# A change to a kernel

A Trainium2 kernel in Tile for eight cores. Each change is traced through the code before it is run; then its result is given, and at the end why.

## The inputs

From the reference program:

~~~python
D_MODEL = 1024
BATCH = 1
SEQ = 512
DEPTH = 1
GRID_W = 64
CTX_LEN = 256
N_MOD = 6
NORM_EPS = 1e-6
FOURIER_GROUPS = 4
FOURIER_GROUP_DIM = 64
FOURIER_WIDTH = FOURIER_GROUPS * FOURIER_GROUP_DIM
DIFF_HEADS = 6
DIFF_HEAD_DIM = 64
DIFF_VALUE_DIM = 2 * DIFF_HEAD_DIM
DIFF_QK_WIDTH = DIFF_HEADS * 2 * DIFF_HEAD_DIM
DIFF_V_WIDTH = DIFF_HEADS * DIFF_VALUE_DIM
IN_WIDTH = FOURIER_WIDTH + 2 * DIFF_QK_WIDTH + DIFF_V_WIDTH
MIX_WIDTH = FOURIER_WIDTH + DIFF_V_WIDTH
QUERY_BLOCK = 128
ROPE_BASE = 10000.0
ROPE_AXIS_DIM = DIFF_HEAD_DIM // 2
N_EXPERTS = 64
TOP_K = 8
N_EXPERT_GROUPS = 8
TOP_K_GROUPS = 4
D_EXPERT = 256
ROUTED_SCALE = 2.5
EXPERT_BLOCK = 128
kernel_name = "hybrid_fourier_diffattn_moe_dit"
_drawn_inputs = setup_float32
def setup_float32(seed: int = 0) -> dict:
    key = jax.random.key(0)
    ks = jax.random.split(key, 26)
    def nrm(k, shape, scale):
        return jax.random.normal(k, shape, jnp.float32) * scale
    def gain(k, shape):
        return 1.0 + 0.1 * jax.random.normal(k, shape, jnp.float32)
    d = D_MODEL
    return {
        "x": nrm(ks[0], (BATCH, SEQ, d), 1.0),
        "c": nrm(ks[1], (BATCH, d), 1.0),
        "ctx": nrm(ks[2], (BATCH, CTX_LEN, d), 1.0),
        "c_ctx": nrm(ks[3], (d,), 1.0),
        "w_mod": nrm(ks[4], (DEPTH, d, N_MOD * d), d ** -0.5),
        "b_mod": nrm(ks[5], (DEPTH, N_MOD * d), 0.02),
        "g_attn_pre": gain(ks[6], (DEPTH, d)),
        "g_attn_post": gain(ks[7], (DEPTH, d)),
        "w_in": nrm(ks[8], (DEPTH, d, IN_WIDTH), d ** -0.5),
        "w_fourier": nrm(ks[9], (DEPTH, FOURIER_GROUPS, FOURIER_GROUP_DIM, FOURIER_GROUP_DIM), FOURIER_GROUP_DIM ** -0.5),
        "lambda_q1": nrm(ks[10], (DEPTH, DIFF_HEAD_DIM), 0.1),
        "lambda_k1": nrm(ks[11], (DEPTH, DIFF_HEAD_DIM), 0.1),
        "lambda_q2": nrm(ks[12], (DEPTH, DIFF_HEAD_DIM), 0.1),
        "lambda_k2": nrm(ks[13], (DEPTH, DIFF_HEAD_DIM), 0.1),
        "g_subln": gain(ks[14], (DEPTH, DIFF_VALUE_DIM)),
        "w_out": nrm(ks[15], (DEPTH, MIX_WIDTH, d), MIX_WIDTH ** -0.5),
        "g_ffn_pre": gain(ks[16], (DEPTH, d)),
        "g_ffn_post": gain(ks[17], (DEPTH, d)),
        "w_router": nrm(ks[18], (DEPTH, d, N_EXPERTS), d ** -0.5),
        "router_bias": nrm(ks[19], (DEPTH, N_EXPERTS), 0.01),
        "w_gate": nrm(ks[20], (DEPTH, N_EXPERTS, d, D_EXPERT), d ** -0.5),
        "w_up": nrm(ks[21], (DEPTH, N_EXPERTS, d, D_EXPERT), d ** -0.5),
        "w_down": nrm(ks[22], (DEPTH, N_EXPERTS, D_EXPERT, d), D_EXPERT ** -0.5),
        "ws_gate": nrm(ks[23], (DEPTH, d, D_EXPERT), d ** -0.5),
        "ws_up": nrm(ks[24], (DEPTH, d, D_EXPERT), d ** -0.5),
        "ws_down": nrm(ks[25], (DEPTH, D_EXPERT, d), D_EXPERT ** -0.5),
    }
def setup_float32(seed=0):
    import zlib
    import numpy as np
    out = dict(_drawn_inputs(seed))
    spreads = {}
    factors = {}
    for name, (base, spread) in spreads.items():
        noise = np.random.default_rng([zlib.crc32(name.encode()), seed]).standard_normal(out[name].shape)
        drawn = base * np.exp(spread * noise) if base else spread * noise
        out[name] = jnp.asarray(drawn.astype(out[name].dtype))
    for name, factor in factors.items():
        out[name] = (out[name] * factor).astype(out[name].dtype)
    return out
def setup_inputs():
    return {k: jnp.asarray(v).astype(jnp.bfloat16) for k, v in setup_float32(0).items()}
~~~

## The kernel

This version passes the check below. Parts that the changes do not touch are left out, as marked.

~~~python
import numpy as np
from concourse import bass, mybir
F32 = mybir.dt.float32
F16 = mybir.dt.float16
BF = mybir.dt.bfloat16
AL = mybir.AluOpType
AF = mybir.ActivationFunctionType
AX = mybir.AxisListType
ALL = ("core_a", "core_b", "hbm")
G8 = [list(range(8))]
EPS = 1e-6
X = 3
TIERS = (3, 8, 24)
XT = 24
NB = 8 + X
def input_shard_spec():
    return {
        "c": (None, ALL),
        "c_ctx": (ALL,),
        "w_mod": (None, ALL, None),
        "x": (None, ALL, None),
        "ctx": (None, ALL, None),
    }
def _tables():
# ... lines 25 to 32 left out
    row, col = np.repeat(np.arange(8), 64), np.tile(np.arange(64), 8)
# ... lines 34 to 64 left out
def kernel(tc, ins, outs):
# ... lines 66 to 78 left out
    ds = bass.ds
    def mm(o, l, r, start, stop):
        return nc.tensor.matmul(o, l, r, start=start, stop=stop, skip_group_check=True)
    from contextlib import ExitStack
    with ExitStack() as es:
        P = es.enter_context(tc.sbuf_pool(name="keep", bufs=1))
        mrecv = P.tile([128, 8, 32], F32, name="mrecv")
        mrecv2 = P.tile([128, 8, 32], F32, name="mrecv2")
        xrecv = P.tile([128, 8, 64], F16, name="xrecv")
        hall = nc.dram_tensor("hall", [640, 1088], BF)
        wall = P.tile([64, 8, 64], F16, name="wall")
        yrecv = P.tile([128, 2, 8, 512], BF, name="yrecv")
        yd = [nc.dram_tensor(f"yd{i}", [640, 1024], BF) for i in range(2)]
        orecv = P.tile([128, 8, 512], BF, name="orecv")
        wg = P.tile([128, 8, 2, 8, 256], BF, name="wg")
# ... lines 94 to 99 left out
        def bcast(dst, src, i, **kw):
            inc = cc.remote_dma_broadcast_einops(dst, src, remote_sem=sem[i], **kw)
            cc.wait_inc(sem[i], inc, acquire=[dst])
        es1 = ExitStack()
        S1 = es1.enter_context(tc.sbuf_pool(name="s1", bufs=1))
        wd = P.tile([128, 8, 2, 1024], BF, name="wd")
        over2 = wd[:].rearrange("p e f d -> p (e f d)")
        cT = P.tile([128, 2], BF, name="cT")
        wmod = over2[:, 0:6144]
        xo = over[0:96, 4608:5632]
        consts = S1.tile([128, 1280], F16, name="consts")
# ... lines 111 to 114 left out
        vr = S1.tile([81, 128], BF, name="vr")
        lamt = S1.tile([128, 4, 64], BF, name="lamt")
        wi = over2[:, 6144:10240].rearrange("p (i k c) -> p i k c", i=4, k=8)
        rank = S1.tile([128, 2], F32, name="rank")
        wf = S1.tile([64, 2, 64], BF, name="wf")
        cs64 = S1.tile([64, 128], F16, name="cs64")
        dft = over[:, 12288:16384].bitcast(F16).rearrange("p (c t n) -> p c t n", c=2, t=4)
        wr = P.tile([128, 8, 64], BF, name="wr")
        rb = P.tile([64, 64], BF, name="rb")
        esel = P.tile([64, 8, 128], F16, name="esel")
        wo = S1.tile([128, 8, 1024], BF, name="wo")
        last, depth = [], [4]
        def bulk(o, i):
            d = nc.sync.dma_start(out=o, in_=i)
            if len(last) >= 4:
                tc.add_manual_dep(d.ins, last[-depth[0]].ins.name, mybir.DependencyInfo(
                    mybir.DependencyClass.Sync, mybir.DependencyReason.DATA), reason="pace bulk loads")
            last.append(d)
            return d
        def small(o, i):
            nc.gpsimd.dma_start(out=o, in_=i)
# ... lines 136 to 146 left out
        kc = P.tile([128, 196], F16, name="kc")
# ... lines 148 to 150 left out
        ones = P.tile([128, 128], BF, name="ones")
        nc.gpsimd.memset(ones[:], 1.0)
        identb = P.tile([128, 128], BF, name="identb")
        nc.vector.tensor_copy(identb[:], ident)
        four = over[:, 5632:6144].bitcast(F16)
        b2 = S1.tile([128, 256], F16, name="b2")
        epst = P.tile([128, 1], F32, name="epst")
        nc.gpsimd.memset(epst[:], EPS)
        nc.scalar.preload_act_table_set("natural_log_exp_and_others")
        def after(d, p, sync=True):
            tc.add_manual_dep(d.ins, p.ins.name, mybir.DependencyInfo(
                mybir.DependencyClass.Sync if sync else mybir.DependencyClass.NoSync, mybir.DependencyReason.DATA), reason="order")
        def table(name, prior):
            after(nc.scalar.preload_act_table_set(name), prior, False)
        def sigm(dst, src):
            e_ = nc.scalar.activation(dst, src, AF.Exp, scale=-1.0)
            nc.vector.tensor_scalar(dst, dst, 1.0e30, 1.0, AL.min, AL.add)
            nc.vector.reciprocal(dst, dst)
            return e_
        def powm(dst, src, mean_n):
            nc.scalar.activation(dst, src, AF.Ln, scale=1.0 / mean_n, bias=epst[:])
            nc.scalar.activation(dst, dst, AF.Exp, scale=-0.5)
        modx = P.tile([128, 48], F32, name="modx")
        modc = P.tile([128, 16], F32, name="modc")
        vcol = P.tile([128, 81], F32, name="vcol")
        ax = P.tile([128, 8], F32, name="ax")
        ac = P.tile([128, 8], F32, name="ac")
        gm2 = P.tile([128, 8], F32, name="gm2")
        a2 = P.tile([128, 8], F32, name="a2")
        gm5 = P.tile([128, 8], F32, name="gm5")
        gsub = P.tile([128, 1], F32, name="gsub")
        xT = P.tile([128, 8, 64], F32, name="xT")
        lam = P.tile([128, 1], F32, name="lam")
        gmb = P.tile([128, 512], F16, name="gmb")
        x1t = P.tile([128, 512], F16, name="x1t")
        sel64 = P.tile([128, 128], F32, name="sel64")
        send = S1.tile([128, 512], F16, name="send")
        with tc.psum_pool(name="ps1", bufs=1) as PS, tc.sbuf_pool(name="w1", bufs=1) as W:
            th = W.tile([128, 2], F32, name="th")
            sigm(th[:], cT[:])
            sl16 = P.tile([128, 2], F16, name="sl16")
            nc.vector.tensor_tensor(sl16[:], th[:], cT[:], AL.mult)
            pm = PS.tile([128, 512], F32, name="pm", tag="m", bufs=2)
            for j in range(16):
                mm(pm[:, 2 * j:2 * j + 2], wmod[:, j * 128:(j + 1) * 128], sl16[:], True, True)
            msend = S1.tile([128, 32], F32, name="msend")
# ... lines 197 to 210 left out
            ss = W.tile([96, 1], F32, name="ss")
            nc.scalar.activation(xn[:], xo[:], AF.Square, accum_out=ss[:])
            rs = W.tile([96, 1], F32, name="rs")
# ... lines 214 to 216 left out
            pt = PS.tile([128, 8, 128], F16, name="pt", tag="t", bufs=1)
            for k in range(8):
                nc.tensor.transpose(pt[:, k, 0:96], xn[:, k * 128:(k + 1) * 128], ident[0:96, 0:96])
            hs = W.tile([128, 8, 96], F16, name="hs")
# ... lines 221 to 233 left out
            def load_wg(t, e):
                for i, nm in enumerate(["w_gate", "w_up"]):
                    for h in range(2):
                        bulk(t[:, e, i, 4 * h:4 * h + 4], ins[nm][0, ds(pid + e * 8, 1), 512 * h:512 * h + 512, :].rearrange("a (k p) f -> p (a k) f", p=128))
            def load_wd(t, e):
                for h in range(2):
                    bulk(t[:, e, h], ins["w_down"][0, ds(pid + e * 8, 1), 128 * h:128 * h + 128, :].rearrange("a p d -> p (a d)"))
            for e in range(4):
                load_wg(wg, e)
            wselt = P.tile([128, 8, 64], F16, name="wselt")
            nc.sync.dma_start(out=wselt[:].rearrange("p j e -> p (j e)"), in_=d_wsel[ds(pid, 1), :].rearrange("a c -> (a c)").partition_broadcast(128))
            bcast(hT, hs[:], 12, repeat="R p k t -> S p R k t")
            iotaX = P.tile([64, XT], F32, name="iotaX")
            nc.gpsimd.iota(iotaX[:], [[1, XT]], base=0, channel_multiplier=0, allow_small_or_imprecise_dtypes=True)
            slotp = P.tile([128, 8 + XT], F32, name="slotp")
            nc.gpsimd.iota(slotp[:, 0:8], [[0, 8]], base=1, channel_multiplier=1, allow_small_or_imprecise_dtypes=True)
            nc.gpsimd.iota(slotp[:, 8:8 + XT], [[128, XT]], base=129, channel_multiplier=1, allow_small_or_imprecise_dtypes=True)
            prow = P.tile([128, 1], F32, name="prow")
            nc.gpsimd.iota(prow[:], [[0, 1]], base=0, channel_multiplier=1, allow_small_or_imprecise_dtypes=True)
            zero = P.tile([128, 1088], BF, name="zero")
# ... lines 254 to 263 left out
            pv = PS.tile([128, 1024], BF, name="pv", tag="m", bufs=2)
            nc.tensor.transpose(pv[:, 0:81], vr[:], identb[0:81, 0:81])
            nc.vector.tensor_copy(vcol[:], pv[:, 0:81])
            pxo = PS.tile([128, 8, 128], BF, name="pxo", tag="t", bufs=1)
# ... lines 268 to 270 left out
            wrm = PS.tile([128, 1024], F32, name="wrm", tag="s", bufs=2)
            for k in range(16):
                mm(wrm[:, 0:512], ident, hs[:].rearrange("p k t -> p (k t)")[:, 0:512], True, True)
            ms = W.tile([128, 16, 2], F32, name="ms")
# ... lines 275 to 286 left out
            def hx(k):
                return hT[:, :, k, 0:64]
            def p8(t):
                return t.rearrange("p (r t) -> p r t", r=8)
            KT = over2[:, 10240:11008].bitcast(F16)
            QT = over2[:, 11008:11520].bitcast(F16)
            V = over2[:, 11520:12288].bitcast(F16).rearrange("p (a d) -> p a d", a=6)
            for wi_i, dst in ((0, QT), (1, KT)):
                pq = PS.tile([128, 512], F32, name="pq", tag="m", bufs=2)
                for k in range(8):
                    mm(p8(pq[:]), wi[:, wi_i, k, :], hx(k), k == 0, k == 7)
                qs = W.tile([128, 512], F16, name="qs")
                nc.scalar.activation(qs[:], pq[:], AF.Copy, scale=0.125 if wi_i == 0 else 1.0)
                pp = PS.tile([128, 1024], F32, name="pp", tag="s", bufs=2)
                mm(pp[:, 0:512], perm, qs[:], True, True)
                t1 = W.tile([128, 512], F16, name="t1")
                nc.vector.tensor_tensor(t1[:], qs[:], cosT, AL.mult)
                t2 = W.tile([128, 512], F16, name="t2")
                nc.vector.tensor_tensor(t2[:], pp[:, 0:512], sinT, AL.mult)
                rp_ = nc.vector.tensor_tensor(dst[:, 0:512], t1[:], t2[:], AL.add)
            lp = W.tile([128, 2, 64], F32, name="lp")
            lp_ = nc.gpsimd.tensor_tensor(lp[:], lamt[:, 0:4:2, :], lamt[:, 1:4:2, :], AL.mult)
            ls = W.tile([128, 2], F32, name="ls")
            for m in range(2):
                nc.scalar.activation(lp[:, m], lp[:, m], AF.Copy, accum_out=ls[:, m:m + 1])
            le = W.tile([128, 2], F32, name="le")
            nc.scalar.activation(le[:], ls[:], AF.Exp)
            lm = W.tile([128, 1], F32, name="lm")
# ... lines 315 to 318 left out
            pk = PS.tile([128, 512], F32, name="pk", tag="m", bufs=2)
# ... lines 320 to 322 left out
            po = PS.tile([128, 512], F32, name="po", tag="po", bufs=1)
            def scores(qb):
                l = W.tile([128, 2], F32, name="l", bufs=2)
                pes = []
                for m in range(2):
                    ps = PS.tile([128, 1024], F32, name="ps", tag="s", bufs=2)
# ... lines 329 to 331 left out
                    nb = W.tile([128, 1], F32, name=f"nb{m}", bufs=2)
# ... lines 333 to 337 left out
            def combine(qb, pes, l):
                rl = W.tile([128, 2], F32, name="rl", bufs=2)
                nc.vector.reciprocal(rl[:], l[:])
                dg = W.tile([128, 2, 128], F16, name="dgA", bufs=2)
                nc.vector.tensor_scalar(dg[:, 0], ident, rl[:, 0:1], None, AL.mult)
                nc.vector.tensor_scalar(dg[:, 1], ident, rl[:, 1:2], lam[:], AL.mult, AL.mult)
                pA = PS.tile([128, 4, 128], F32, name="pA", tag="t", bufs=1)
                pB = PS.tile([128, 4, 128], F32, name="pB", tag="m", bufs=2)
# ... lines 346 to 349 left out
                AT = W.tile([128, 6, 128], F16, name="AT", bufs=2)
                nc.scalar.copy(AT[:, 0:4], pA[:])
                nc.vector.tensor_copy(AT[:, 4:6], pB[:, 0:2])
                return AT
            def values(qb, AT):
                for kt in range(6):
                    mm(po[:, qb * 128:(qb + 1) * 128], V[:, kt, :], AT[:, kt, :], kt == 0, kt == 5)
            VT = W.tile([128, 768], F16, name="VT")
            for lo, n, t0 in ((0, 512, 0), (512, 256, 64)):
                pvv = PS.tile([128, 512], F32, name="pvv", tag="m", bufs=2)
                for k in range(8):
                    mm(p8(pvv[:, 0:n]), wi[:, 2, k, :], hT[:, :, k, t0:t0 + n // 8], k == 0, k == 7)
                nc.scalar.copy(VT[:, lo:lo + n], pvv[:, 0:n])
            pb = PS.tile([128, 512], F32, name="pb", tag="m", bufs=2)
            for g in range(2):
                for cs in range(2):
                    mm(pb[64 * g:64 * g + 64, cs * 64:cs * 64 + 64], cs64[:, cs * 64:cs * 64 + 64], wf[:, g, :], True, True)
            for g in range(2):
                for cs in range(2):
# ... lines 369 to 373 left out
            ptv = PS.tile([128, 8, 128], F16, name="ptv", tag="t", bufs=1)
            for t in range(6):
                nc.tensor.transpose(ptv[:, t, :], VT[:, t * 128:(t + 1) * 128], ident)
            nc.vector.tensor_copy(V, ptv[:, 0:6])
            pf = PS.tile([128, 512], F32, name="pf", tag="m", bufs=2)
            for k in range(8):
                mm(p8(pf[:]), wi[:, 3, k, :], hx(k), k == 0, k == 7)
            fT = W.tile([128, 512], F16, name="fT")
# ... lines 382 to 384 left out
            Gt = W.tile([128, 4, 256], F16, name="Gt")
            for h in range(2):
                pg_ = PS.tile([128, 2, 256], F32, name="pg_", tag="m", bufs=2)
                for t in range(2):
                    mm(pg_[:, t, :], fT[:, (2 * h + t) * 128:(2 * h + t + 1) * 128], b2[:], True, True)
                nc.scalar.copy(Gt[:, 2 * h:2 * h + 2, :], pg_[:])
            sc_[2] = scores(2)
            cb_[1] = combine(1, *sc_[1])
            values(0, cb_[0])
            pfo = PS.tile([128, 512], F32, name="pfo", tag="m", bufs=2)
            for cs in range(2):
                for t in range(4):
                    mm(pfo[:], Gt[:, t, cs * 128:(cs + 1) * 128], dft[:, cs, t, :], cs == 0 and t == 0, cs == 1 and t == 3)
            nc.vector.tensor_scalar(four[:], pfo[:], rank[:, 1:2], None, AL.mult)
            pm2 = PS.tile([128, 512], F32, name="pm2", tag="m", bufs=2)
            for j in range(32):
                mm(pm2[:, j:j + 1], wmod[:, (16 + j) * 128:(17 + j) * 128], sl16[:, 0:1], True, True)
            msend2 = P.tile([128, 32], F32, name="msend2")
            nc.vector.tensor_copy(msend2[:], pm2[:, 0:32])
            bcast(mrecv2[:], msend2[:], 2, repeat="R p f -> S p R f")
            ms2 = W.tile([128, 32], F32, name="ms2")
            nc.vector.reduce_sum(ms2[:], mrecv2[:].rearrange("p r f -> p f r"), axis=AX.X)
            nc.vector.tensor_tensor(modx[:, 16:48], ms2[:], vcol[:, 16:48], AL.add)
            nc.vector.tensor_tensor(gm2[:], modx[:, 16:24], vcol[:, 56:64], AL.mult)
            nc.vector.scalar_tensor_tensor(a2[:], modx[:, 32:40], 1.0, vcol[:, 64:72], AL.add, AL.mult)
            nc.vector.tensor_tensor(gm5[:], modx[:, 40:48], vcol[:, 72:80], AL.mult)
            s64_ = nc.gpsimd.tensor_copy(sel64[:], kc[:, 0:128])
            dg = W.tile([128, 8, 128], F16, name="dg")
            dg_ = nc.gpsimd.tensor_tensor(dg[:], ident.unsqueeze(1).to_broadcast([128, 8, 128]), gm5[:].unsqueeze(2).to_broadcast([128, 8, 128]), AL.mult)
            after(s64_, dg_, False)
            onef = W.tile([128, 64], F16, name="onef")
# ... lines 416 to 421 left out
            for e in (3, 4, 0, 1, 2):
                if e == 1:
                    gate2 = len(last)
                load_wd(wd, e)
            sq = W.tile([128, 512], BF, name="sq")
            pss = PS.tile([128, 1024], F32, name="pss", tag="s", bufs=2)
            rso = W.tile([128, 512], F32, name="rso")
            mix = W.tile([128, 512], F16, name="mix")
            sends = []
            def subln(h):
                hs_l = slice(h * 256, h * 256 + 256)
                nc.scalar.activation(sq[:, hs_l], po[:, hs_l], AF.Square)
                mm(pss[:, hs_l], ones[:], sq[:, hs_l], True, True)
                powm(rso[:, hs_l], pss[:, hs_l], 128.0)
                nc.vector.scalar_tensor_tensor(mix[:, hs_l], po[:, hs_l], gsub[:], rso[:, hs_l], AL.mult, AL.mult)
                sends.append(nc.vector.tensor_tensor(send[:, hs_l], mix[:, hs_l], four[:, hs_l], AL.add))
            subln(0)
            values(3, cb_[3])
# ... lines 440 to 442 left out
            wrm2 = PS.tile([128, 1024], F32, name="wrm2", tag="s", bufs=2)
            for k in range(7):
                mm(wrm2[:, 0:512], ones[:], sq[:], True, True)
            py = PS.tile([128, 8, 64], F32, name="py", tag="m", bufs=2)
            for j in range(8):
                for r in range(8):
                    mm(py[:, j, :], wo[:, r, j * 128:(j + 1) * 128], xrecv[:, r, :], r == 0, r == 7)
            def colb(v):
                return v.unsqueeze(2).to_broadcast([128, 8, 64])
            def rowb(v):
                return v.unsqueeze(1).to_broadcast([128, 8, 64])
            def rstd64(src):
                sqq = W.tile([128, 8, 64], BF, name="sqq")
                nc.scalar.activation(sqq[:], src, AF.Square)
                pr = PS.tile([128, 64], F32, name="pr", tag="s", bufs=2)
                for j in range(8):
                    mm(pr[:], ones[:], sqq[:, j, :], j == 0, j == 7)
                r_ = W.tile([128, 64], F32, name="r_")
                powm(r_[:], pr[:], 1024.0)
                return r_
            r1 = rstd64(py[:])
            x1 = P.tile([128, 8, 64], F32, name="x1")
            u1 = W.tile([128, 8, 64], F32, name="u1")
            nc.vector.tensor_tensor(u1[:], py[:], colb(gm2[:]), AL.mult)
            nc.vector.tensor_tensor(u1[:], u1[:], rowb(r1[:]), AL.mult)
            nc.vector.tensor_tensor(x1[:], u1[:], xT[:], AL.add)
            r2 = rstd64(x1[:])
            u2 = W.tile([128, 8, 64], F32, name="u2")
            nc.vector.tensor_tensor(u2[:], x1[:], colb(a2[:]), AL.mult)
            nc.vector.tensor_tensor(u2[:], u2[:], rowb(r2[:]), AL.mult)
            h2 = P.tile([128, 8, 64], F16, name="h2")
            nc.vector.tensor_tensor(h2[:], u2[:], colb(modx[:, 24:32]), AL.add)
            pl = PS.tile([64, 64], F32, name="pl", tag="m", bufs=2)
            for j in range(8):
                mm(pl[:], h2[:, j, :], wr[:, j, :], j == 0, j == 7)
            h2b = P.tile([128, 8, 64], BF, name="h2b")
            nc.scalar.copy(h2b[:], h2[:])
            pht = PS.tile([64, 8, 128], BF, name="pht", tag="t", bufs=1)
            for j in range(8):
                nc.tensor.transpose(pht[:, j, :], h2b[:, j, :], identb[:])
            htok = P.tile([64, 1024], BF, name="htok")
            nc.scalar.copy(htok[:], pht[:].rearrange("p j d -> p (j d)"))
            bcast(hall[0:512, 0:1024].rearrange("(r p) f -> p r f", r=8), htok[:], 3, repeat="R p f -> S p R f")
            sc = W.tile([64, 64], F32, name="sc")
            sigr = sigm(sc[:], pl[:])
            sel = W.tile([64, 8, 8], F32, name="sel")
            nc.vector.tensor_tensor(sel[:].rearrange("p g e -> p (g e)"), sc[:], rb[:], AL.add)
            g8 = W.tile([64, 8, 8], F32, name="g8")
            for g in range(8):
                nc.vector.max(g8[:, g, :], sel[:, g, :])
            NEG = -1.0e30
            gsx = W.tile([64, 12], F32, name="gsx")
            nc.vector.memset(gsx[:], NEG)
            nc.vector.tensor_tensor(gsx[:, 0:8], g8[:, :, 0], g8[:, :, 1], AL.add)
            t8 = W.tile([64, 8], F32, name="t8")
            nc.vector.max(t8[:], gsx[:, 0:8])
            nc.vector.memset(t8[:, 4:8], NEG)
            grep = W.tile([64, 12], F32, name="grep")
            nc.vector.match_replace(grep[:], t8[:], gsx[:], -3.0e30)
            gpen = W.tile([64, 8], F32, name="gpen")
            nc.vector.tensor_scalar(gpen[:], grep[:, 0:8], -2.0e30, NEG, AL.is_gt, AL.mult)
            msel = W.tile([64, 8, 8], F32, name="msel")
            nc.vector.tensor_tensor(msel[:], sel[:], gpen[:].unsqueeze(2).to_broadcast([64, 8, 8]), AL.add)
            mflat = msel[:].rearrange("p g e -> p (g e)")
            e8 = W.tile([64, 8], F32, name="e8")
            nc.vector.max(e8[:], mflat)
            rep = W.tile([64, 64], F32, name="rep")
            nc.vector.match_replace(rep[:], e8[:], mflat, -3.0e30)
            wsum = W.tile([64, 1], F32, name="wsum")
            wts = W.tile([64, 64], F32, name="wts")
            nc.vector.tensor_scalar(rep[:], rep[:], -2.0e30, None, AL.is_lt)
            nc.vector.scalar_tensor_tensor(wts[:], rep[:], 1.0, sc[:], AL.mult, AL.mult, accum_out=wsum[:])
            nc.vector.tensor_scalar(wsum[:], wsum[:], 1e-20, None, AL.add)
            rws = W.tile([64, 1], F32, name="rws")
            nc.vector.reciprocal(rws[:], wsum[:])
            w16 = w16p = P.tile([64, 64], F16, name="w16")
            nc.vector.tensor_scalar(w16[:], wts[:], rws[:], 2.5, AL.mult, AL.mult)
            pwt = PS.tile([64, 64], F16, name="pwt", tag="s", bufs=2)
            nc.tensor.transpose(pwt[:], w16[:], ident[0:64, 0:64])
            wT = P.tile([64, 64], F16, name="wT")
            after(last[gate2], nc.vector.tensor_copy(wT[:], pwt[:]))
            bcast(wall[:], wT[:], 4, repeat="R e t -> S e R t")
            bcast(hall[0:512, 1024:1088].rearrange("(r p) f -> p r f", r=8), w16p[:].bitcast(BF), 9, repeat="R p f -> S p R f")
            x1h = W.tile([128, 8, 64], F16, name="x1h")
            nc.gpsimd.tensor_copy(x1h[:], x1[:])
            for t_, what in ((gmb, 0), (x1t, 1)):
                pgm = PS.tile([128, 512], F32, name="pgm", tag="m", bufs=2)
                for j in range(8):
                    o = pgm[64 * (j // 4):64 * (j // 4) + 64, (j % 4) * 128:(j % 4) * 128 + 128]
                    if what == 0:
                        mm(o, onef[:], dg[:, j, :], True, True)
                    else:
                        mm(o, x1h[:, j, :], ident, True, True)
                nc.scalar.copy(t_[:], pgm[:])
        es1.close()
        S2 = es.enter_context(tc.sbuf_pool(name="s2", bufs=1, reuse_waits="tile"))
        gate3 = len(last)
        depth[0] = 2
        load_wd(wd, 5)
        for e in (4, 5, 7):
            load_wg(wg, e)
        wsg = S2.tile([128, 2, 8, 256], BF, name="wsg")
        wsd = S2.tile([128, 2, 1024], BF, name="wsd")
        for i, nm in enumerate(["ws_gate", "ws_up"]):
            for h in range(2):
                bulk(wsg[:, i, 4 * h:4 * h + 4], ins[nm][0, 512 * h:512 * h + 512].rearrange("(k p) f -> p k f", p=128))
        for h in range(2):
            bulk(wsd[:, h, :], ins["ws_down"][0, 128 * h:128 * h + 128, :])
        PE = mybir.EngineType.PE
        T = nc.tensor
        wflat = wall[:].rearrange("e r t -> e (r t)")
        row = S2.tile([1, 8 + XT + 8], mybir.dt.int32, name="row")
        RX, RT = 8, 8 + XT
        esel8 = esel[:, :, 0]
        shs = S2.tile([128, 512], F16, name="shs")
        def load(a, n, lo, hi, why):
            return nc.values_load_multi_w_load_instructions(row[0:1, a:a + n], engines=(PE,), min_val=lo, max_val=hi, skip_runtime_bounds_check_because=why)[1]
        def tables(lo, hi, W, PS):
            n = hi - lo
            nc.vector.tensor_copy(Ex[:, lo:hi], oh16[:, lo:hi].unsqueeze(2).to_broadcast([64, n, 128]))
            for c in range(lo, hi, 8):
                w_ = min(8, hi - c)
                pwx = PS.tile([128, 512], F32, name="pwx", tag="d", bufs=2)
                Exd = W.tile([64, 8, 64], F16, name="Exd", bufs=1)
                nc.vector.tensor_tensor(Exd[:, 0:w_], oh16[:, c:c + w_].unsqueeze(2).to_broadcast([64, w_, 64]), identb[0:64, 0:64].unsqueeze(1).to_broadcast([64, w_, 64]), AL.mult)
                mm(pwx[:, 0:64 * w_], ones[0:64, :], Exd[:, 0:w_].rearrange("k x e -> k (x e)"), True, True)
                nc.scalar.copy(wselx[:, c:c + w_].rearrange("p x e -> p (x e)"), pwx[:, 0:64 * w_])
        gath, done = [], []
        def find(b, W, PS):
            pbc = PS.tile([128, 512], F32, name="pbc", tag="b", bufs=3)
            mm(pbc[:], esel[:, b, :] if b < 8 else Ex[:, b - 8, :], cum[:], True, True)
            jk = W.tile([128, 512], BF, name=f"jk{b % 2}", bufs=1)
            cnt = W.tile([128, 1], F32, name="cnt")
            if b % 2:
                nc.vector.tensor_scalar(jk[:], pbc[:], slotp[:, b:b + 1], 0.0, AL.is_lt, AL.add, accum_out=cnt[:])
            else:
                sgn = W.tile([128, 1], F32, name="sgn")
                nc.scalar.activation(jk[:], pbc[:], AF.Sign, bias=slotn[:, b:b + 1], accum_out=sgn[:])
                c_ = nc.gpsimd.tensor_scalar(cnt[:], sgn[:], -0.5, 256.0, AL.mult, AL.add)
                if gath:
                    after(c_, gath[-1], False)
            V_ = nc.vector if b % 2 else nc.gpsimd
            pad = W.tile([128, 1], F32, name="pad")
            V_.tensor_scalar(pad[:], cnt[:], 512.0, prow[:], AL.is_ge, AL.mult)
            idx = W.tile([128, 1], mybir.dt.uint32, name="idx", bufs=NB)
            done[:] = [V_.tensor_scalar(idx[:], cnt[:], pad[:], None, AL.add)]
            ht = W.tile([128, 1088], BF, name="ht", bufs=8)
            gath[:] = [nc.gpsimd.indirect_dma_start(out=ht[:], out_offset=None, in_=hall[:, :], in_offset=bass.IndirectOffsetOnAxis(ap=idx[:, 0:1], axis=0))]
            return ht, idx
        def block(b, m, W, PS, ex, acc, pgu):
            ht, idx = m
            pt = PS.tile([128, 8, 128], BF, name="pt", tag="b", bufs=3)
            for k in range(8):
                nc.tensor.transpose(pt[:, k, :], ht[:, k * 128:(k + 1) * 128], identb[:])
            hG = W.tile([128, 8, 128], BF, name="hG", bufs=2)
            nc.vector.tensor_copy(hG[:, 0:4], pt[:, 0:4])
            nc.scalar.copy(hG[:, 4:8], pt[:, 4:8])
            jw = W.tile([128, 64], F16, name="jw", bufs=1)
            ws_ = W.tile([128, 1], F32, name="ws_", bufs=4)
            nc.vector.scalar_tensor_tensor(jw[:], ht[:, 1024:1088].bitcast(F16), 1.0, wselt[:, b, :] if b < 8 else wselx[:, b - 8, :], AL.mult, AL.mult, accum_out=ws_[:])
            yield
            pgb = pgu[b % 2]
            g_, u_ = pgb[:, 0], pgb[:, 1]
            sg = W.tile([128, 2, 128], BF, name="sg")
            at = W.tile([128, 2, 128], BF, name="at")
            if ex is None:
                r = T.shape_register(b)
                for i in range(2):
                    for f in range(2):
                        for k in range(8):
                            mm(pgb[:, i, f, :].shape_from_register(r), wg[:, b, i, k, f * 128:f * 128 + 128],
                               hG[:, k, :].shape_from_register(r), k == 0, k == 7)
                nc.scalar.activation(sg[:], g_, AF.Silu)
                nc.vector.tensor_tensor(at[:], sg[:], u_, AL.mult)
                yield
            else:
                for k in range(8):
                    mm(pgb[:].rearrange("p i f m -> p i (f m)"), hG[:, k, :],
                       wg[:, ds(ex, 1), :, k, :].rearrange("p a i m -> p (a i) m"), k == 0, k == 7)
                nc.scalar.activation(sg[:], g_, AF.Silu)
                am = W.tile([128, 2, 128], BF, name="am")
                nc.vector.tensor_tensor(am[:], sg[:], u_, AL.mult)
                yield
                pt2 = PS.tile([128, 8, 128], BF, name="pt2", tag="b", bufs=3)
                for f in range(2):
                    nc.tensor.transpose(pt2[:, f, :], am[:, f, :], identb[:])
                nc.vector.tensor_copy(at[:], pt2[:, 0:2, :])
            outS = W.tile([128, 1024], BF, name="outS", bufs=3)
            for h in range(2):
                pd = PS.tile([128, 512], F32, name="pd", tag="d", bufs=2)
                hs = slice(h * 512, h * 512 + 512)
                for f in range(2):
                    rw = wd[:, b, f, hs] if ex is None else wd[:, ds(ex, 1), f, hs].rearrange("p a c -> p (a c)")
                    mm(pd[:], at[:, f, :], rw, f == 0, f == 1)
                if h:
                    nc.scalar.activation(outS[:, hs], pd[:], AF.Copy, scale=ws_[:])
                else:
                    nc.vector.tensor_scalar(outS[:, hs], pd[:], ws_[:], None, AL.mult)
            nc.gpsimd.indirect_dma_start(out=yd[acc][:, :], out_offset=bass.IndirectOffsetOnAxis(ap=idx[:, 0:1], axis=0), in_=outS[:], in_offset=None, compute_op=AL.add)
        def exchange(i):
            for h in range(2):
                bcast(yrecv[64 * h:64 * h + 64, i], yd[i][0:512, h * 512:(h + 1) * 512].rearrange("(s p) f -> p s f", s=8), (5, 7, 10, 11)[2 * i + h], rearrange="R p S f -> S p R f")
        def run(blocks, late=None, more=None):
            n, t = len(blocks), 0
            while t < n + 2:
                if t == 4 and late:
                    blocks = blocks + more(late())
                    n = len(blocks)
                for i in (t, t - 1, t - 2):
                    if 0 <= i < n:
                        next(blocks[i], None)
                t += 1
        ENG = mybir.EngineType
        with tc.psum_pool(name="psm", bufs=1) as PS, tc.sbuf_pool(name="wm", bufs=2) as W:
            pgu = [PS.tile([128, 2, 2, 128], F32, name=f"pgu{i}") for i in range(2)]
            pg = [t[:, 0] for t in pgu]
            pu = [t[:, 1] for t in pgu]
            for i in range(2):
                nc.vector.memset(pgu[i][:], 0.0)
            slotn = S2.tile([128, 8 + XT], F32, name="slotn")
            nc.gpsimd.tensor_scalar(slotn[:, 0:8], slotp[:, 0:8], -1.0, 0.5, AL.mult, AL.add)
            own = W.tile([64, 2], F16, name="own", bufs=1)
            own32 = W.tile([64, 1], F32, name="own32", bufs=1)
            nc.vector.reduce_sum(own32[:], esel8, axis=AX.X)
            nc.vector.tensor_copy(own[:, 0:1], own32[:])
            nc.vector.tensor_tensor(own[:, 1:2], own32[:], kc[0:64, 192:193], AL.mult)
            table("silu_and_others", sigr)
            mask = W.tile([64, 512], F16, name="mask", bufs=1)
            nc.vector.tensor_scalar(mask[:], wflat, 0.0, None, AL.is_gt)
            cum = S2.tile([64, 512], F16, name="cum")
            nc.vector.tensor_tensor_scan(cum[:], mask[:], mask[:], 0.0, AL.add, AL.max)
            n16 = cum[:, 511:512]
            pr8 = PS.tile([128, 128], F32, name="pr8")
            mm(pr8[0:1, 8:16], n16, esel8, True, True)
            nc.vector.tensor_scalar(row[:, 0:8], pr8[0:1, 8:16], 128.0, 1.0, AL.min, AL.max)
            Ex = S2.tile([64, XT, 128], F16, name="Ex")
            wselx = S2.tile([128, XT, 64], F16, name="wselx")
            oh16 = S2.tile([64, XT], F16, name="oh16")
            def choose():
                qq = W.tile([64, 3], F32, name="qq", bufs=1)
                q32 = W.tile([64, 1], F32, name="q32", bufs=1)
                q_ = nc.vector.tensor_scalar(qq[:], kc[0:64, 193:196], n16, 0.0, AL.is_lt, AL.add, accum_out=q32[:])
                after(q_, done[0], False)
                q16 = W.tile([64, 1], F16, name="q16", bufs=1)
                nc.vector.tensor_copy(q16[:], q32[:])
                mm(pr8[0:64, 0:1], kc[0:64, 128:192], q16[:], True, True)
                cst = W.tile([64, 2], F32, name="cst", bufs=1)
                nc.vector.tensor_copy(cst[:, 0:1], pr8[0:64, 0:1])
                nc.vector.tensor_tensor(cst[:, 1:2], cst[:, 0:1], q32[:], AL.add)
                c16 = W.tile([64, 1], F16, name="c16", bufs=1)
                nc.vector.tensor_copy(c16[:], cst[:, 0:1])
                cB = W.tile([64, 128], F16, name="cB", bufs=1)
                nc.vector.tensor_copy(cB[:], c16[:].to_broadcast([64, 128]))
                oh = W.tile([64, XT], F32, name="oh", bufs=1)
                nc.vector.tensor_scalar(oh[:], iotaX[:], cst[:, 1:2], own32[:], AL.is_lt, AL.mult)
                nc.vector.scalar_tensor_tensor(oh16[:], iotaX[:], cst[:, 0:1], oh[:], AL.is_ge, AL.mult)
                tables(0, X, W, PS)
                mm(pr8[0:1, 64:64 + XT], own[:, 1:2], oh16[:], True, True)
                mm(pr8[0:1, 32:33], q16[:], own[:, 0:1], True, True)
                mm(pr8[:, 96:96 + XT], cB[:], oh16[:], True, True)
                nc.vector.tensor_copy(row[:, RX:RX + XT], pr8[0:1, 64:64 + XT])
                nc.vector.tensor_copy(row[:, RT:RT + 1], pr8[0:1, 32:33])
                nc.vector.scalar_tensor_tensor(slotp[:, 8:8 + XT], pr8[:, 96:96 + XT], -128.0, slotp[:, 8:8 + XT], AL.mult, AL.add)
                nc.vector.tensor_scalar(slotn[:, 8:], slotp[:, 8:], -1.0, 0.5, AL.mult, AL.add)
            meta = []
            for b in range(8):
                meta.append(find(b, W, PS))
                if b == 0:
                    after(last[gate3], done[0])
                if b == 3:
                    choose()
            def extras():
                meta.extend([find(b, W, PS) for b in range(8, NB)])
                return load(RX, X, 0, 7, "a local expert number, or 0 where unused")
            vN = load(0, 8, 1, 128, "clamped to 1..128 above")
            for e in range(8):
                T.move_shape([T.shape_register(e)], [[(1, vN[e])]])
            run([block(b, meta[b], W, PS, None, b % 2, pgu) for b in range(8)], extras,
                lambda vX: [block(b, meta[b], W, PS, vX[b - 8], b % 2, pgu) for b in range(8, NB)])
            exchange(1)
            pss = pgu[0][:, :, :, 0:64]
            for i in range(2):
                for f in range(2):
                    for k in range(8):
                        mm(pss[:, i, f], wsg[:, i, k, f * 128:(f + 1) * 128], h2b[:, k, :], k == 0, k == 7)
            ssg = W.tile([128, 2, 64], F32, name="ssg", bufs=1)
            nc.scalar.activation(ssg[:], pss[:, 0], AF.Silu)
            sact = W.tile([128, 2, 64], BF, name="sact", bufs=1)
            nc.vector.tensor_tensor(sact[:], ssg[:], pss[:, 1], AL.mult)
            pfs = PS.tile([128, 512], F32, name="pfs", tag="d", bufs=2)
            for h in range(2):
                for f in range(2):
                    mm(pfs[64 * h:64 * h + 64, :], sact[:, f, :], wsd[:, f, h * 512:(h + 1) * 512], f == 0, f == 1)
            shc = nc.scalar.copy(shs[:], pfs[:])
        S_all = nc.values_load(row[0:1, RT:RT + 1], min_val=0, max_val=24, skip_runtime_bounds_check_because="at most three further blocks for each of eight experts")
        def tier(lo, hi):
            gath.clear()
            with tc.psum_pool(name=f"pst{lo}", bufs=1) as PS, tc.sbuf_pool(name=f"wt{lo}", bufs=2) as W:
                pgx = [PS.tile([128, 2, 2, 128], F32, name=f"pgv{i}") for i in range(2)]
                tables(lo, hi, W, PS)
                vY = load(RX + lo, hi - lo, 0, 7, "a local expert number, or 0 where unused")
                for x in range(lo, hi):
                    run([block(8 + x, find(8 + x, W, PS), W, PS, vY[x - lo], 0, pgx)])
        with tc.If(S_all > TIERS[0]):
            tier(TIERS[0], TIERS[1])
            with tc.If(S_all > TIERS[1]):
                tier(TIERS[1], TIERS[2])
        with tc.psum_pool(name="ps3", bufs=1) as PS, tc.sbuf_pool(name="w3", bufs=2) as W:
            exchange(0)
            pf = PS.tile([128, 512], F32, name="pf")
            pw = PS.tile([128, 512], F32, name="pw")
            first = mm(pf[:], identb[:], shs[:], True, False)
            after(nc.scalar.preload_act_table_set("natural_log_exp_and_others"), first)
            for i in (1, 0):
                for k in range(5 if i else 0):
                    mm(pw[:], identb[:], shs[:], True, True)
                for r in range(8):
                    mm(pf[:], identb[:], yrecv[:, i, r, :], False, i == 0 and r == 7)
            jks = W.tile([128, 512], BF, name="jks", bufs=1)
            ssq = W.tile([128, 1], F32, name="ssq", bufs=1)
            nc.scalar.activation(jks[:], pf[:], AF.Square, accum_out=ssq[:])
            u = W.tile([128, 512], F32, name="u", bufs=1)
            nc.vector.tensor_tensor(u[:], pf[:], gmb[:], AL.mult)
            pr = PS.tile([128, 8], F32, name="pr")
            mm(pr[:, 0:1], sel64[:], ssq[:], True, True)
            r3 = W.tile([128, 1], F32, name="r3")
            powm(r3[:], pr[:, 0:1], 1024.0)
            osend = P.tile([128, 512], BF, name="osend")
            nc.vector.scalar_tensor_tensor(osend[:], u[:], r3[:], x1t[:], AL.mult, AL.add)
            for h in range(2):
                hp = slice(64 * h, 64 * h + 64)
                bcast(orecv[hp], osend[hp], (6, 13)[h], repeat="R p f -> S p R f")
            for h in range(2):
                nc.sync.dma_start(out=out[0][:, h * 512:h * 512 + 512].rearrange("(r p) f -> p r f", p=64), in_=orecv[64 * h:64 * h + 64])
~~~

## The check

Each version is built for the chip and then run in the instruction-level simulator with its race detector on. The run must end, and the outputs must be finite and agree with the reference within bounds. A version can fail by a data race, a semaphore race, a deadlock, NaN or inf, wrong values, a read of memory that it has not written, or a refusal by the build. The simulator fills memory that was never written with NaN and refuses most reads of bytes that still belong to an earlier tile. Tile gives a tile its slot at its first write; tiles of one tag take their slots in the order in which the code first writes them, while other ready work may be reordered; a deadlock over slots is found when the kernel is built. The race detector takes semaphore waits and drains, with what follows from them, as order. Queue order serves between TensorE's matmuls and transposes, except in the row-tile case below; on another engine it does not order a compute instruction's write after an earlier compute instruction's read, whatever the distance. It also counts as data races, when nothing orders them, two engines on one PSUM bank and 32-partition quadrant, reads included; two matmuls from different row tiles of one tiling mode into one bank and quadrant; and two Pool instructions in which different Q7 cores both read or both write the same 16 partitions, the cores being counted from each operand's start partition. A wait on an engine's compute instruction covers its earlier compute instructions. Most reads of SBUF or PSUM bytes last written under another tensor's name are refused, padding included.

## Change 1, to the kernel above

~~~diff
--- before.py
+++ after.py
@@ -551,25 +551,28 @@
         PE = mybir.EngineType.PE
         T = nc.tensor
         wflat = wall[:].rearrange("e r t -> e (r t)")
-        row = S2.tile([1, 8 + XT + 8], mybir.dt.int32, name="row")
-        RX, RT = 8, 8 + XT
+        row = S2.tile([1, 8 + 2 * XT + 8], mybir.dt.int32, name="row")
+        RX, RT, RN = 8, 8 + XT, 16 + XT
         esel8 = esel[:, :, 0]
         shs = S2.tile([128, 512], F16, name="shs")
         def load(a, n, lo, hi, why):
             return nc.values_load_multi_w_load_instructions(row[0:1, a:a + n], engines=(PE,), min_val=lo, max_val=hi, skip_runtime_bounds_check_because=why)[1]
+        def shape(a, counts):
+            for i, v in enumerate(counts):
+                T.move_shape([T.shape_register(a + i)], [[(1, v)]])
         def tables(lo, hi, W, PS):
             n = hi - lo
             nc.vector.tensor_copy(Ex[:, lo:hi], oh16[:, lo:hi].unsqueeze(2).to_broadcast([64, n, 128]))
             for c in range(lo, hi, 8):
                 w_ = min(8, hi - c)
-                pwx = PS.tile([128, 512], F32, name="pwx", tag="d", bufs=2)
+                pwx = PS.tile([128, 512], F32, name="pwx", tag="d", bufs=3)
                 Exd = W.tile([64, 8, 64], F16, name="Exd", bufs=1)
                 nc.vector.tensor_tensor(Exd[:, 0:w_], oh16[:, c:c + w_].unsqueeze(2).to_broadcast([64, w_, 64]), identb[0:64, 0:64].unsqueeze(1).to_broadcast([64, w_, 64]), AL.mult)
                 mm(pwx[:, 0:64 * w_], ones[0:64, :], Exd[:, 0:w_].rearrange("k x e -> k (x e)"), True, True)
                 nc.scalar.copy(wselx[:, c:c + w_].rearrange("p x e -> p (x e)"), pwx[:, 0:64 * w_])
         gath, done = [], []
         def find(b, W, PS):
-            pbc = PS.tile([128, 512], F32, name="pbc", tag="b", bufs=3)
+            pbc = PS.tile([128, 512], F32, name="pbc", tag="d", bufs=3)
             mm(pbc[:], esel[:, b, :] if b < 8 else Ex[:, b - 8, :], cum[:], True, True)
             jk = W.tile([128, 512], BF, name=f"jk{b % 2}", bufs=1)
             cnt = W.tile([128, 1], F32, name="cnt")
@@ -589,11 +592,12 @@
             ht = W.tile([128, 1088], BF, name="ht", bufs=8)
             gath[:] = [nc.gpsimd.indirect_dma_start(out=ht[:], out_offset=None, in_=hall[:, :], in_offset=bass.IndirectOffsetOnAxis(ap=idx[:, 0:1], axis=0))]
             return ht, idx
-        def block(b, m, W, PS, ex, acc, pgu):
+        def block(b, m, W, PS, ex, acc, pgu, ptt):
             ht, idx = m
-            pt = PS.tile([128, 8, 128], BF, name="pt", tag="b", bufs=3)
+            r = T.shape_register(min(b, NB))
+            pt = ptt[b % len(ptt)]
             for k in range(8):
-                nc.tensor.transpose(pt[:, k, :], ht[:, k * 128:(k + 1) * 128], identb[:])
+                nc.tensor.matmul(pt[:, k, :].shape_from_register(r), ht[:, k * 128:(k + 1) * 128], identb[:].shape_from_register(r), start=True, stop=True, is_transpose=True, skip_group_check=True)
             hG = W.tile([128, 8, 128], BF, name="hG", bufs=2)
             nc.vector.tensor_copy(hG[:, 0:4], pt[:, 0:4])
             nc.scalar.copy(hG[:, 4:8], pt[:, 4:8])
@@ -605,31 +609,18 @@
             g_, u_ = pgb[:, 0], pgb[:, 1]
             sg = W.tile([128, 2, 128], BF, name="sg")
             at = W.tile([128, 2, 128], BF, name="at")
-            if ex is None:
-                r = T.shape_register(b)
-                for i in range(2):
-                    for f in range(2):
-                        for k in range(8):
-                            mm(pgb[:, i, f, :].shape_from_register(r), wg[:, b, i, k, f * 128:f * 128 + 128],
-                               hG[:, k, :].shape_from_register(r), k == 0, k == 7)
-                nc.scalar.activation(sg[:], g_, AF.Silu)
-                nc.vector.tensor_tensor(at[:], sg[:], u_, AL.mult)
-                yield
-            else:
-                for k in range(8):
-                    mm(pgb[:].rearrange("p i f m -> p i (f m)"), hG[:, k, :],
-                       wg[:, ds(ex, 1), :, k, :].rearrange("p a i m -> p (a i) m"), k == 0, k == 7)
-                nc.scalar.activation(sg[:], g_, AF.Silu)
-                am = W.tile([128, 2, 128], BF, name="am")
-                nc.vector.tensor_tensor(am[:], sg[:], u_, AL.mult)
-                yield
-                pt2 = PS.tile([128, 8, 128], BF, name="pt2", tag="b", bufs=3)
+            for i in range(2):
                 for f in range(2):
-                    nc.tensor.transpose(pt2[:, f, :], am[:, f, :], identb[:])
-                nc.vector.tensor_copy(at[:], pt2[:, 0:2, :])
+                    for k in range(8):
+                        fs = slice(f * 128, f * 128 + 128)
+                        w_ = wg[:, b, i, k, fs] if ex is None else wg[:, ds(ex, 1), i, k, fs].rearrange("p a f -> p (a f)")
+                        mm(pgb[:, i, f, :].shape_from_register(r), w_, hG[:, k, :].shape_from_register(r), k == 0, k == 7)
+            nc.scalar.activation(sg[:], g_, AF.Silu)
+            nc.vector.tensor_tensor(at[:], sg[:], u_, AL.mult)
+            yield
             outS = W.tile([128, 1024], BF, name="outS", bufs=3)
             for h in range(2):
-                pd = PS.tile([128, 512], F32, name="pd", tag="d", bufs=2)
+                pd = PS.tile([128, 512], F32, name="pd", tag="d", bufs=3)
                 hs = slice(h * 512, h * 512 + 512)
                 for f in range(2):
                     rw = wd[:, b, f, hs] if ex is None else wd[:, ds(ex, 1), f, hs].rearrange("p a c -> p (a c)")
@@ -659,6 +650,9 @@
             pu = [t[:, 1] for t in pgu]
             for i in range(2):
                 nc.vector.memset(pgu[i][:], 0.0)
+            ptt = [PS.tile([128, 8, 128], BF, name=f"pt{i}") for i in range(2)]
+            for i in range(2):
+                nc.vector.memset(ptt[i][:].rearrange("p k t -> p (k t)").bitcast(F32), 0.0)
             slotn = S2.tile([128, 8 + XT], F32, name="slotn")
             nc.gpsimd.tensor_scalar(slotn[:, 0:8], slotp[:, 0:8], -1.0, 0.5, AL.mult, AL.add)
             own = W.tile([64, 2], F16, name="own", bufs=1)
@@ -698,11 +692,15 @@
                 nc.vector.scalar_tensor_tensor(oh16[:], iotaX[:], cst[:, 0:1], oh[:], AL.is_ge, AL.mult)
                 tables(0, X, W, PS)
                 mm(pr8[0:1, 64:64 + XT], own[:, 1:2], oh16[:], True, True)
-                mm(pr8[0:1, 32:33], q16[:], own[:, 0:1], True, True)
+                mm(pr8[0:1, 60:61], q16[:], own[:, 0:1], True, True)
+                mm(pr8[0:1, 32:32 + XT], n16, oh16[:], True, True)
                 mm(pr8[:, 96:96 + XT], cB[:], oh16[:], True, True)
                 nc.vector.tensor_copy(row[:, RX:RX + XT], pr8[0:1, 64:64 + XT])
-                nc.vector.tensor_copy(row[:, RT:RT + 1], pr8[0:1, 32:33])
+                nc.vector.tensor_copy(row[:, RT:RT + 1], pr8[0:1, 60:61])
                 nc.vector.scalar_tensor_tensor(slotp[:, 8:8 + XT], pr8[:, 96:96 + XT], -128.0, slotp[:, 8:8 + XT], AL.mult, AL.add)
+                left = W.tile([1, XT], F32, name="left", bufs=1)
+                nc.vector.scalar_tensor_tensor(left[:], pr8[0:1, 32:32 + XT], 1.0, slotp[0:1, 8:8 + XT], AL.add, AL.subtract)
+                nc.vector.tensor_scalar(row[:, RN:RN + XT], left[:], 1.0, 128.0, AL.max, AL.min)
                 nc.vector.tensor_scalar(slotn[:, 8:], slotp[:, 8:], -1.0, 0.5, AL.mult, AL.add)
             meta = []
             for b in range(8):
@@ -713,12 +711,13 @@
                     choose()
             def extras():
                 meta.extend([find(b, W, PS) for b in range(8, NB)])
-                return load(RX, X, 0, 7, "a local expert number, or 0 where unused")
+                vX = load(RX, X, 0, 7, "a local expert number, or 0 where unused")
+                shape(8, load(RN, X, 1, 128, "clamped to 1..128 above"))
+                return vX
             vN = load(0, 8, 1, 128, "clamped to 1..128 above")
-            for e in range(8):
-                T.move_shape([T.shape_register(e)], [[(1, vN[e])]])
-            run([block(b, meta[b], W, PS, None, b % 2, pgu) for b in range(8)], extras,
-                lambda vX: [block(b, meta[b], W, PS, vX[b - 8], b % 2, pgu) for b in range(8, NB)])
+            shape(0, vN)
+            run([block(b, meta[b], W, PS, None, b % 2, pgu, ptt) for b in range(8)], extras,
+                lambda vX: [block(b, meta[b], W, PS, vX[b - 8], b % 2, pgu, ptt) for b in range(8, NB)])
             exchange(1)
             pss = pgu[0][:, :, :, 0:64]
             for i in range(2):
@@ -729,7 +728,7 @@
             nc.scalar.activation(ssg[:], pss[:, 0], AF.Silu)
             sact = W.tile([128, 2, 64], BF, name="sact", bufs=1)
             nc.vector.tensor_tensor(sact[:], ssg[:], pss[:, 1], AL.mult)
-            pfs = PS.tile([128, 512], F32, name="pfs", tag="d", bufs=2)
+            pfs = PS.tile([128, 512], F32, name="pfs", tag="d", bufs=3)
             for h in range(2):
                 for f in range(2):
                     mm(pfs[64 * h:64 * h + 64, :], sact[:, f, :], wsd[:, f, h * 512:(h + 1) * 512], f == 0, f == 1)
@@ -739,10 +738,16 @@
             gath.clear()
             with tc.psum_pool(name=f"pst{lo}", bufs=1) as PS, tc.sbuf_pool(name=f"wt{lo}", bufs=2) as W:
                 pgx = [PS.tile([128, 2, 2, 128], F32, name=f"pgv{i}") for i in range(2)]
+                ptx = [PS.tile([128, 8, 128], BF, name="ptx")]
+                for t in pgx:
+                    nc.vector.memset(t[:], 0.0)
+                nc.vector.memset(ptx[0][:].rearrange("p k t -> p (k t)").bitcast(F32), 0.0)
                 tables(lo, hi, W, PS)
                 vY = load(RX + lo, hi - lo, 0, 7, "a local expert number, or 0 where unused")
+                vM = load(RN + lo, hi - lo, 1, 128, "clamped to 1..128 above")
                 for x in range(lo, hi):
-                    run([block(8 + x, find(8 + x, W, PS), W, PS, vY[x - lo], 0, pgx)])
+                    shape(NB, vM[x - lo:x - lo + 1])
+                    run([block(8 + x, find(8 + x, W, PS), W, PS, vY[x - lo], 0, pgx, ptx)])
         with tc.If(S_all > TIERS[0]):
             tier(TIERS[0], TIERS[1])
             with tc.If(S_all > TIERS[1]):
~~~

### Trace

1. Inventory, in diff order.
 - `row` grows to 64 int32; `RN = 40`; `shape()` helper wraps `move_shape`.
 - `pwx`, `pd`, `pfs` move to tag "d" with 3 bufs; `pbc` moves from tag "b" to "d".
 - `block` takes `ptt`; transposes become `matmul(..., is_transpose=True)` with a register-held width.
 - Extra blocks use the main-block gate/up form, with `wg[:, ds(ex, 1), ...]` stationary; `am` and `pt2` go.
 - `ptt` is two kept PSUM tiles, memset as F32.
 - `choose` gains one matmul into `pr8[0:1, 32:56]`, moves the total to column 60, and writes `left` and `row[40:64]`.
 - `extras` loads counts and sets shape registers 8 to 10; tiers get `ptx`, memsets, `vM` and register 11.

2. PSUM banks in `psm`. `pgu` is 2×2×128×4 = 2048 bytes, one bank each: 2. `ptt` is 8×128×2 = 2048 bytes: 2. `pr8` takes 1, tag "d" takes 3. The sum is 8, exactly the eight banks. A tier pool needs 2 + 1 + 3 = 6, opened after `psm` closes. Space holds.

3. Can the merged tag "d" form a slot cycle? First writes go: pbc 0..3, pwx from `choose`, pbc 4..7, pd for block 0 (two, at t=2), block 1 (t=3), then pbc 8..10 at t=4, then pd for block 2. Each pbc is read only by its `jk` instruction, each pd by its `outS` half, each pwx by the copy to `wselx`; every reader is written in code before the tile three places later. pbc 8 needs `Ex`, made in `choose`. Gather 8 needs the `ht` slot of block 0, whose last readers (transposes and `jw`) were written at t=0; gather 10 needs block 2's, at t=2. Each of these slot waits points backwards in the code, so tag "d" and `ht` form no cycle by themselves.

4. `row` indices. RX covers 8..31, RT is 32, RN covers 40..63 of 64. No overlap.

5. `pr8` columns. 0 holds the start, 8..15 the counts, 32..55 the new product, 60 the total, 64..87 and 96..119 the others. Does a later `start=True` spoil an earlier result? The Trainium skill's PSUM page says such a matmul clears bits, not data, and none of these accumulates further. Vector reads of the same bank against PE writes are serialized by dependency tracking within the tensor.

6. Value of `left`. The product is `n16`ᵀ·`oh16`: the count n of the expert owning extra slot x, 0 if unused. `slotp[0, 8+x]` was 129 + 128x, less 128·start by the line just above. So `left` = n + 1 − 129 − 128(x − start) = n − 128 − 128(x − start). For n = 200 at x = start this is 72, right. For n = 300 at the second slot, 44. An unused slot 0 gives −128, clamped to 1. The operand order of `scalar_tensor_tensor` (in0 add 1, then subtract in1) fits. One PSUM input, one SBUF input, both on partition 0: legal. Counts up to 512 are exact in F16.

7. The shaped transpose. Stationary is `ht` [token, d], moving is `identb[:, 0:r]`; out[d, n] = sum over token of ht[token, d]·I[token, n] = ht[n, d]. This is the `out = in.T @ identity` order. First trip b=0, say r=65: columns 0..64 of each k are written. The skill's PSUM page warns that a 2-byte transpose writes pairs and an odd count zeroes the half-word after. Column 65 becomes zero; since an odd r is at most 127, that half-word lies within the same k, at most column 127, so the next k is untouched. Each k starts at 256·k bytes, word aligned, unit step, so columns 0..r−1 land at their own addresses.

8. Are the columns past r ever unwritten? `hG` copies all 128 columns. For b=0 and 1 the rest is zero from `memset(ptt[i]...bitcast(F32))`, a 4-byte Vector write covering 1024 BF elements under the same tile. For b=2..10 the rest is zero or stale finite data of earlier blocks in the same tile, tensor name unchanged. `pgb` columns past r are likewise zero or stale but finite.

9. Do stale columns reach the result? Those of `pgb` give rows m ≥ r of `pd`, scaled by `ws_[m]`. Rows past the count have cnt = 512, hence idx = 512 + p, the padding rows of `hall` (their zero fill is in left-out lines). Before the change the main blocks already had rows past r multiplied by that weight. The zero weight gives zero, scattered into rows 512 and up of `yd`, outside the `0:512` sent by `exchange`. Sound for used and unused blocks alike.

10. Extra-block compute. `pgb[:, i, f, :]` now holds [expert feature, token], so `at` = silu(g)·u is already what `mm(pd[:], at[:, f, :], rw, ...)` needs as stationary, and dropping `pt2` is consistent. `wg[:, ds(ex, 1), i, k, fs]` is [128, 1, 128], flattened to [128, 128], the same slice as the main path with b replaced. Each (i, f) group finishes its eight k before the next `start`, so bits cleared over the bank do no harm. A register-offset stationary operand is new; a register offset on `wg` as moving was used before, and the skill does not state a ban.

11. Races on kept tiles. `ptt[b % 2]` is rewritten by block b after Vector and Scalar read block b−2's; the dependency tracker sees the same tensor and emits the waits. Vector and Scalar reading its two halves share a bank, which bank-level tracking serializes as for the old `pt`. Memset against the first transpose is an ordinary tracked pair.

12. Shape registers. 8..10 are set at t=4 from `row[40:43]`; blocks 8..10 first run at t=8, so RAW order is by code on one engine. Register 11 is rewritten for each x in a tier, where a reordered `move_shape` would be harmful; these tiers run only if `S_all` exceeds 3. Whether register tracking covers the rewrite, how many shape registers exist, and whether 16 + 16 values fit in the second tier are not stated in the skill.

13. SBUF. `am` (512 bytes × 2) goes; `left` and 96 bytes of `row` come. Growth is negative or trivial.

14. Weighing. No certain fault follows. The riskiest new access is `hG`'s full-width read of a transpose written only r wide; the F32 memset of `ptt` closes it, and the matmuls read only the first r columns of `hG`. Left over are builder limits on registers and on a shaped transpose. The forecast is that it passes.

Verdict before the run: it passes the check (chance of passing: 79 in 100).

### Result

The version passed the check.

## Why change 1 passed

A near version read memory that it had not written, or went out of bounds:

~~~text
concourse.bass_interp.WorkerFailure: Worker process crashed during simulation: 1 (exit code 1), 2 (exit code 1), 3 (exit code 1), 4 (exit code 1), 6 (exit code 1), 7 (exit code 1), 8 (exit code 1)
Worker 1 raised RuntimeError: Attempt to read data for psum tensor pt_1167 (id: 59) accessed memory that's potentially conflicting with
- pbc_1098 (line 575, id: 57)
(The other workers' errors are in this exception's `raised`, and on stderr.)
~~~

From that version to this one (the hunks that bear on the fault; 5 others are left out):

~~~diff
--- before.py
+++ after.py
@@ -573,5 +573,5 @@
         gath, done = [], []
         def find(b, W, PS):
-            pbc = PS.tile([128, 512], F32, name="pbc", tag="b", bufs=3)
+            pbc = PS.tile([128, 512], F32, name="pbc", tag="d", bufs=3)
             mm(pbc[:], esel[:, b, :] if b < 8 else Ex[:, b - 8, :], cum[:], True, True)
             jk = W.tile([128, 512], BF, name=f"jk{b % 2}", bufs=1)
@@ -593,8 +593,8 @@
             gath[:] = [nc.gpsimd.indirect_dma_start(out=ht[:], out_offset=None, in_=hall[:, :], in_offset=bass.IndirectOffsetOnAxis(ap=idx[:, 0:1], axis=0))]
             return ht, idx
-        def block(b, m, W, PS, ex, acc, pgu):
+        def block(b, m, W, PS, ex, acc, pgu, ptt):
             ht, idx = m
             r = T.shape_register(min(b, NB))
-            pt = PS.tile([128, 8, 128], BF, name="pt", tag="b", bufs=3)
+            pt = ptt[b % len(ptt)]
             for k in range(8):
                 nc.tensor.matmul(pt[:, k, :].shape_from_register(r), ht[:, k * 128:(k + 1) * 128], identb[:].shape_from_register(r), start=True, stop=True, is_transpose=True, skip_group_check=True)
@@ -651,4 +651,7 @@
             for i in range(2):
                 nc.vector.memset(pgu[i][:], 0.0)
+            ptt = [PS.tile([128, 8, 128], BF, name=f"pt{i}") for i in range(2)]
+            for i in range(2):
+                nc.vector.memset(ptt[i][:].rearrange("p k t -> p (k t)").bitcast(F32), 0.0)
             slotn = S2.tile([128, 8 + XT], F32, name="slotn")
             nc.gpsimd.tensor_scalar(slotn[:, 0:8], slotp[:, 0:8], -1.0, 0.5, AL.mult, AL.add)
@@ -736,4 +739,8 @@
             with tc.psum_pool(name=f"pst{lo}", bufs=1) as PS, tc.sbuf_pool(name=f"wt{lo}", bufs=2) as W:
                 pgx = [PS.tile([128, 2, 2, 128], F32, name=f"pgv{i}") for i in range(2)]
+                ptx = [PS.tile([128, 8, 128], BF, name="ptx")]
+                for t in pgx:
+                    nc.vector.memset(t[:], 0.0)
+                nc.vector.memset(ptx[0][:].rearrange("p k t -> p (k t)").bitcast(F32), 0.0)
                 tables(lo, hi, W, PS)
                 vY = load(RX + lo, hi - lo, 0, 7, "a local expert number, or 0 where unused")
~~~

The place that could most easily break is the full-width evacuation after a narrowed transpose. `pt[:, k, :].shape_from_register(r)` writes only r of 128 columns per k, yet `nc.vector.tensor_copy(hG[:, 0:4], pt[:, 0:4])` and `nc.scalar.copy(hG[:, 4:8], pt[:, 4:8])` read all 128.

What keeps it right is `ptt`: two kept tiles, allocated once, cleared in full by `nc.vector.memset(ptt[i][:]...bitcast(F32), 0.0)` and reused by `pt = ptt[b % len(ptt)]`. Any column past r therefore holds zero or an earlier block's finite data under the same tensor name. `ptx` does this for the tiers.

The near version took a fresh `pt` from tag "b" on every call, sharing three slots with `pbc`. The columns the transpose skipped still held bytes of the slot's previous tile. The message names that pair: a read of `pt_1167` conflicts with `pbc_1098`. The deciding rule, a refusal to read bytes last written under another tile, comes from the check and the message.

The stale token columns of `hG` enter no matmul, since its moving operand is `hG[:, k, :].shape_from_register(r)`; those of `pgb` only reach rows of `pd` that `ws_` weights by zero and that scatter to rows 512 and up. Moving `pbc` to tag "d" keeps the banks at 2 + 2 + 1 + 3 = 8.

On a chip. No chip run of this version is shown, and a pass in the simulator leaves that open.

The trace in hindsight. The forecast was right. Step 8 decided it, naming the full-width copy of `pt` into `hG` and the memset that covers it; step 9 closed the values. Step 1 has one false detail: `pwx`, `pd` and `pfs` do not move to tag "d"; they had that tag before, and only their `bufs` rises from 2 to 3. The order in step 3 holds: in `run`, the third stage of block 0 comes at t=2 and that of block 1 at t=3, and "gather 10 needs block 2's, at t=2" holds as well. Step 9 rested partly on left-out lines for the fill of `hall`'s padding rows. Step 12's doubts on register count and loaded values are settled for the build by the pass; whether the tier arms executed is not shown.

To carry over. When a PSUM write is narrowed to a register-held width while its reader keeps the full width, check that the tile has been initialised in full under its own name, as the kept ones are here, and is not a fresh slot shared with other tiles and left unfilled.
